# A change to a kernel

A Trainium2 kernel in raw Bass. Each change is traced through the code before it is run; then its result is given, and at the end why.

## The inputs

From the reference program:

~~~python
D_MODEL = 2048
BATCH = 1
SEQ = 256
DEPTH = 1
HEAD_DIM = 128
N_HEAD_SLOTS = 8
DILATED_GROUPS = ((128, 1), (512, 4), (2048, 16))
N_GROUPS = len(DILATED_GROUPS)
ATTN_WIDTH = N_HEAD_SLOTS * HEAD_DIM
POOL_WINDOWS = (2, 4, 8, 16)
N_POOL_GROUPS = len(POOL_WINDOWS)
POOL_WIDTH = D_MODEL // 2
POOL_GROUP = POOL_WIDTH // N_POOL_GROUPS
N_BRANCHES = 2
SPLIT_SIZES = (N_GROUPS * ATTN_WIDTH,
               N_GROUPS * ATTN_WIDTH,
               N_GROUPS * ATTN_WIDTH,
               ATTN_WIDTH,
               POOL_WIDTH,
               POOL_WIDTH,
               N_BRANCHES * D_MODEL)
IN_WIDTH = sum(SPLIT_SIZES)
DEEPNORM_ALPHA = (2.0 * DEPTH) ** 0.25
DEEPNORM_BETA = (8.0 * DEPTH) ** -0.25
LN_EPS = 1e-5
NEG_INF = -1e30
kernel_name = "hybrid_dilated_attn_pool_gated_deepnorm"
_drawn_inputs = setup_inputs
def setup_inputs(seed: int = 0) -> dict:
    key = jax.random.key(seed)
    ks = jax.random.split(key, 11)
    f32 = jnp.float32
    x = jax.random.normal(ks[0], (BATCH, SEQ, D_MODEL), f32)
    w_in = jax.random.normal(ks[1], (DEPTH, D_MODEL, IN_WIDTH), f32) * D_MODEL ** -0.5
    b_gate = jax.random.normal(ks[2], (DEPTH, N_BRANCHES * D_MODEL), f32) * 0.02
    w_pool = jax.random.normal(ks[3], (DEPTH, N_POOL_GROUPS, POOL_GROUP, POOL_GROUP), f32) * POOL_GROUP ** -0.5
    pool_scale = 1.0 + 0.02 * jax.random.normal(ks[4], (DEPTH, POOL_WIDTH), f32)
    w_proj_attn = jax.random.normal(ks[5], (DEPTH, ATTN_WIDTH, D_MODEL), f32) * ATTN_WIDTH ** -0.5 * DEEPNORM_BETA
    w_proj_pool = jax.random.normal(ks[6], (DEPTH, POOL_WIDTH, D_MODEL), f32) * POOL_WIDTH ** -0.5 * DEEPNORM_BETA
    w_out = jax.random.normal(ks[7], (DEPTH, D_MODEL, D_MODEL), f32) * D_MODEL ** -0.5 * DEEPNORM_BETA
    ln_gamma = 1.0 + 0.02 * jax.random.normal(ks[8], (DEPTH, D_MODEL), f32)
    ln_beta = 0.02 * jax.random.normal(ks[9], (DEPTH, D_MODEL), f32)
    return {"x": x, "w_in": w_in, "b_gate": b_gate, "w_pool": w_pool, "pool_scale": pool_scale,
            "w_proj_attn": w_proj_attn, "w_proj_pool": w_proj_pool, "w_out": w_out,
            "ln_gamma": ln_gamma, "ln_beta": ln_beta}
def setup_inputs(seed=0):
    import zlib
    import numpy as np
    out = dict(_drawn_inputs(seed))
    spreads = {}
    factors = {'b_gate': 8.0,
     'pool_scale': 8.0,
     'w_proj_attn': 3.109,
     'ln_gamma': 2.862,
     'ln_beta': 2.783}
    for name, (base, spread) in spreads.items():
        noise = np.random.default_rng([zlib.crc32(name.encode()), seed]).standard_normal(out[name].shape)
        drawn = base * np.exp(spread * noise) if base else spread * noise
        out[name] = __import__('jax').numpy.asarray(drawn.astype(out[name].dtype))
    for name, factor in factors.items():
        out[name] = (out[name] * factor).astype(out[name].dtype)
    return out
~~~

## The kernel

This version passes the check below. Parts that the changes do not touch are left out, as marked.

~~~python
from contextlib import ExitStack
import numpy as np
import concourse.bass as bass
from concourse import mybir
F32 = mybir.dt.float32
F32R = mybir.dt.float32r
ALU = mybir.AluOpType
ACT = mybir.ActivationFunctionType
P = 128
SEQ = 256
D_MODEL = 2048
HEADS = 8
HEAD_DIM = 128
DILATED = ((128, 1), (512, 4), (2048, 16))
GROUPS = len(DILATED)
POOL_WINDOWS = (2, 4, 8, 16)
POOL_GROUP = 256
POOL_WIDTH = D_MODEL // 2
POOL_TILES = POOL_WIDTH // P
POOL_STEPS = 4
POOL_COEFS = POOL_STEPS + 1
LN_EPS = 1e-5
ALPHA = 2.0 ** 0.25
SCALE = HEAD_DIM ** -0.5
NEG_INF = -1e30
TT = SEQ // P
KT = D_MODEL // P
OT = D_MODEL // P
HALF = KT // 2
CHUNK = KT * P
RING = 3
AHEAD = 2
WARM_UP = 10
PIECES = tuple((k, k + 2) for k in range(0, KT, 2))
ABREAST = RING
SIDE_BY_SIDE = 5
APART = (ABREAST - 1, ABREAST)
PIECE_COLS = SEQ + ABREAST * P
A_STEPS, A_CHUNKS = HEADS, 12
B_STEPS, B_CHUNKS = 4, 12
A_BANKED = A_CHUNKS - GROUPS
POOL_MAP = A_STEPS * A_CHUNKS
B_FIRST = POOL_MAP + 1
C_FIRST = B_FIRST + B_STEPS * B_CHUNKS
CHUNKS = C_FIRST + OT
BLOCK = 512
ROWS = 5
BLOCKS = D_MODEL // BLOCK
BLOCK_CHUNKS = OT // BLOCKS
BLOCK_KT = KT // BLOCK_CHUNKS
FROM = 1
V_FIRST, Z_ATTN, U_POOL, Z_POOL = 6, 9, 10, 11
SCORES_AFTER, SOFTMAX_SUM, PT_AFTER, PT_SPLIT = 6, 7, 8, 9
assert V_FIRST % RING == 0 and GROUPS == RING
KEYS = SEQ + (GROUPS - 1) * P
PT_BANKS = 2
PAD = 16
assert all(dilation % TT == 0 for _, dilation in DILATED[1:])
TOKENS = np.arange(SEQ).reshape(P, TT).T.reshape(-1)
def banked(n, j):
    if n == 0:
        return j - min(max(j - V_FIRST, 0), GROUPS)
    return A_STEPS * A_BANKED + n - B_FIRST + j
def banked_per(n):
    return A_BANKED if n == 0 else B_CHUNKS
def layer_kernel(nc, first_d, x_d, stream_d, bias_d, scale_d, gamma_d, rows_d, row_kind_d, ident_d, mask_d,
                 coef_d, inv_d, beta_d, out_d):
    with ExitStack() as ctx:
        def sem(name):
            return ctx.enter_context(nc.semaphore(name))
        def psum(name, shape):
            return ctx.enter_context(nc.psum_tensor(name, shape, F32))
        arena = ctx.enter_context(nc.sbuf_tensor("arena", [P, 206 * 256], F32))
        del arena
        base = nc.sbuf_base - 206 * 1024
        base = (base + 31) // 32 * 32
        def place(at, items):
            made = []
            for name, shape, dt in items:
                made.append(nc.alloc_sbuf_tensor_at(name, [P] + shape, dt, offset=at))
                at += 4 * int(np.prod(shape))
            return at, made
        at, (xt, w_raw, w_hi, w_lo, ident, coef, gate_bias, half_bias, pool_scale,
             nmax, smax, den, rden, stats, mv, rstd, shift_parts, shift,
             row_kind) = place(base, [
                 ("xt", [KT, 2, SEQ], F32R),
                 ("w_raw", [RING, CHUNK], F32), ("w_hi", [RING, CHUNK], F32R),
                 ("w_lo", [RING, CHUNK], F32R), ("ident", [P], F32),
                 ("coef", [POOL_TILES * POOL_COEFS], F32), ("gate_bias", [2 * OT], F32),
                 ("half_bias", [2 * OT], F32), ("pool_scale", [POOL_TILES], F32),
                 ("nmax", [8], F32), ("smax", [8], F32), ("den", [8], F32), ("rden", [8], F32),
                 ("stats", [TT, 2 * BLOCKS, 6], F32), ("mv", [TT, 8], F32), ("rstd", [8], F32),
                 ("shift_parts", [TT, 8], F32), ("shift", [8], F32),
                 ("row_kind", [8], F32)])
        at_ya = at
        at, (ya,) = place(at_ya, [("ya", [HEADS, 2, SEQ], F32R)])
        at_p = at
        at, (p_hi, p_lo) = place(at_p, [("p_hi", [POOL_TILES, SEQ], F32R),
                                        ("p_lo", [POOL_TILES, SEQ], F32R)])
        at_szp = at
        at, (szp, corr, gate_f, th_gate, gate, mixed_f, sum_f) = place(at, [
            ("szp", [POOL_TILES, SEQ], F32), ("corr", [2, SEQ], F32), ("gate_f", [2, SEQ], F32),
            ("th_gate", [2, SEQ], F32), ("gate", [2, SEQ], F32), ("mixed_f", [SEQ], F32),
            ("sum_f", [SEQ], F32)])
        at_phase = at
        end_a, (q_hi, q_lo, keys, v_hi, v_lo, mask, s_sb, pt, mixed_corr, silu_za,
                qk_f, u_pad, pool_a, pool_b, inv) = place(at_phase, [
                    ("q_hi", [GROUPS, SEQ], F32R), ("q_lo", [GROUPS, SEQ], F32R),
                    ("keys", [GROUPS, 2, SEQ], F32R),
                    ("v_hi", [TT, GROUPS * P], F32R),
                    ("v_lo", [TT, GROUPS * P], F32R), ("mask", [TT, KEYS], F32),
                    ("s_sb", [TT, KEYS], F32), ("pt", [PT_BANKS, 2, 512], F32R),
                    ("mixed_corr", [SEQ], F32), ("silu_za", [SEQ], F32),
                    ("qk_f", [2, SEQ], F32), ("u_pad", [PAD + SEQ], F32), ("pool_a", [PAD + SEQ], F32),
                    ("pool_b", [PAD + SEQ], F32), ("inv", [POOL_TILES, PAD], F32)])
        _, (first_raw,) = place(at_ya + 2048, [("first_raw", [KT * PIECE_COLS], F32)])
        assert at_ya + 2048 + KT * PIECE_COLS * 4 <= at_phase
        _, (zeros,) = place(at_ya, [("zeros", [512], F32R)])
        end_b, (yp, merged) = place(at_phase, [
            ("yp", [POOL_TILES, 2, SEQ], F32R), ("merged", [OT, 2, SEQ], F32R)])
        _, (yp_f,) = place(end_b - 2 * 2 * SEQ * 4, [("yp_f", [2, 2 * SEQ], F32)])
        _, (res,) = place(at_p, [("res", [TT, D_MODEL], F32)])
        _, (gamma, rows) = place(at_ya, [("gamma", [D_MODEL], F32), ("rows", [D_MODEL], F32)])
        _, (rows_hi, rows_signed) = place(at_phase, [
            ("rows_hi", [D_MODEL], F32), ("rows_signed", [D_MODEL], F32)])
        _, (shift_rows, row_parts) = place(at_szp, [
            ("shift_rows", [TT, P], F32R), ("row_parts", [D_MODEL], F32R)])
        _, (last_hi, last_lo, beta, shifted) = place(base, [
            ("last_hi", [CHUNK], F32R), ("last_lo", [CHUNK], F32R), ("beta", [D_MODEL], F32),
            ("shifted", [2, BLOCK], F32)])
        _, (corr_pair, pair_f) = place(at_szp, [("corr_pair", [2, SEQ], F32), ("pair_f", [2, SEQ], F32)])
        assert max(end_a, end_b) <= nc.sbuf_usable_end, (end_a, end_b, nc.sbuf_usable_end)
        proj_ps = psum("proj_ps", [P, 2, 512])
        attn_ps = psum("attn_ps", [P, 4 * 512])
        value_ps = psum("value_ps", [P, 512])
        mixed_ps = psum("mixed_ps", [P, 512])
        v_ps = (attn_ps[:, 1536:1536 + GROUPS * P], value_ps[:, 0:GROUPS * P])
        proj_pair = attn_ps[:, 0:1024].rearrange("p (b c) -> p b c", b=2)
        def block_sum(c, t):
            return (value_ps, mixed_ps)[t] if c % 2 == 0 else attn_ps[:, (2 + t) * 512:(3 + t) * 512]
        HALF_BLOCK = BLOCK // 2
        def last_sum(h):
            return attn_ps[:, 3 * 512:3 * 512 + HALF_BLOCK] if h == 0 else mixed_ps[:, 0:HALF_BLOCK]
        def norm_shift(c):
            return attn_ps[:, c * 512:(c + 1) * 512] if c < 2 else proj_ps[:, c - 2, :]
# ... lines 146 to 155 left out
        lo_split = sem("lo_split")
        chunk_done = sem("chunk_done")
# ... lines 158 to 160 left out
        bias_ready = sem("bias_ready")
# ... lines 162 to 173 left out
        mixed_free = sem("mixed_free")
        y_split = sem("y_split")
        pool_split = sem("pool_split")
        pool_ready = sem("pool_ready")
        yp_f_ready = sem("yp_f_ready")
        yp_hi_done = sem("yp_hi_done")
# ... lines 180 to 194 left out
        N_CONSTS = 6
        CONSTS = 16 * N_CONSTS
        block = ctx.enter_context(nc.Block())
        def piece_cols(q):
            return slice(PIECES[q][0] * P, PIECES[q][1] * P)
        def piece_raw(q):
            return first_raw[:, PIECES[q][0] * PIECE_COLS:PIECES[q][1] * PIECE_COLS]
        def piece_x(q):
            before, upto = PIECES[q]
            return piece_raw(q)[:, 0:(upto - before) * SEQ].rearrange("p (k s) -> p k s", s=SEQ)
        def piece_w(q):
            before, upto = PIECES[q]
            return piece_raw(q)[:, (upto - before) * SEQ:(upto - before) * PIECE_COLS].rearrange(
                "p (n c) -> p n c", n=ABREAST)
        def parts_of(q):
            return [slice(n, n + 1) for n in range(ABREAST)] if q == 0 else [slice(0, ABREAST)]
        def parts_done(n, q):
            return n + 1 if q == 0 else ABREAST + q
        def apart(j):
            return attn_ps[:, (j - APART[0]) * 512:(j - APART[0] + 1) * 512]
        def landed(eng, n, j, i, per):
            eng.wait_ge(raw_landed[(n + j) % RING], 16 * ((n + j) // RING) + i * (16 * per // RING))
        @block.sync
        def _(sp):
            def load(slot, chunk):
                sp.dma_start(w_raw[:, slot, :], stream_d[chunk, :, :]).then_inc(raw_landed[slot], 16)
            for q, (before, upto) in enumerate(PIECES):
                lies = slice(P * before * PIECE_COLS, P * upto * PIECE_COLS)
# ... lines 223 to 229 left out
            with sp.Fori(1, whole) as i:
                for j in range(RING):
                    sp.wait_ge(lo_split, i * (2 * RING) + 2 * (j + 1))
                    sp.dma_start(w_raw[:, j, :],
                                 stream_d[bass.ds(i * RING + (RING + j), 1), :, :]
                                 .rearrange("a p n -> (a p) n")).then_inc(raw_landed[j], 16)
            for n in range(RING * (whole + 1), CHUNKS):
                sp.wait_ge(lo_split, 2 * (n - RING + 1))
                load(n % RING, n)
            for n in range(TT * BLOCKS):
# ... lines 240 to 244 left out
        def _(pe):
            mm, turn = nc.tensor.matmul, nc.tensor.transpose
            ring_hi = w_hi[:, :, :].rearrange("p r c -> p (r c)")
            ring_lo = w_lo[:, :, :].rearrange("p r c -> p (r c)")
            def product(out, a_hi, a_lo, b_hi, b_lo, first=True, last=True):
                mm(out, a_hi, b_hi, start=first, stop=False)
                mm(out, a_hi, b_lo, start=False, stop=False)
                return mm(out, a_lo, b_hi, start=False, stop=last)
            def k_tile(bank, tile, slot, k, first, last):
                cols = slice(k * P, (k + 1) * P)
                mm(bank, w_hi[:, slot, cols], tile.rearrange("p a s -> p (a s)"), start=first, stop=False)
                return mm(bank[:, SEQ:2 * SEQ], w_lo[:, slot, cols], tile[:, 0, :], start=False, stop=last)
            def chunk(n, j, i, per, moving):
                slot = (n + j) % RING
                for half in range(2):
                    pe.wait_ge(lo_split, 2 * (n + j) + half + 1 + i * (2 * per))
                    for k in range(half * HALF, (half + 1) * HALF):
                        bank, tile, first, last = moving(k)
                        done = k_tile(bank, tile, slot, k, first, last)
                done.then_inc(chunk_done, 1)
            def next_bank(n, j, i):
                pe.wait_ge(proj_free, FROM + banked(n, j) + i * banked_per(n))
            def from_x(bank):
                return lambda k: (proj_ps[:, bank, :], xt[:, k, :, :], k == 0, k == KT - 1)
            def first_bank(n):
                return apart(n) if n in APART else proj_ps[:, n, :]
            def first_part(n, q):
                pe.wait_ge(x_lo_done, q + 1)
                pe.wait_ge(piece_lo_done, parts_done(n, q))
                for k in range(*PIECES[q]):
                    done = k_tile(first_bank(n), xt[:, k, :, :], n, k, k == 0, k == KT - 1)
                return done
            def first_chunks():
                for q in range(SIDE_BY_SIDE):
                    for n in range(ABREAST):
                        first_part(n, q)
                for n in range(ABREAST):
                    for q in range(SIDE_BY_SIDE, len(PIECES)):
                        done = first_part(n, q)
                    done.then_inc(chunk_done, 1)
            def scores(i):
                pe.wait_ge(qk_split, i * (2 * GROUPS) + 2 * GROUPS)
                pe.wait_ge(pt_split, FROM + i * PT_BANKS)
                for t in range(TT):
                    q = slice(t * P, (t + 1) * P)
                    out = attn_ps[:, t * 512:(t + 1) * 512].rearrange("p (a c) -> p a c", a=2)
                    for g in range(1, GROUPS):
                        cols = slice((g - 1) * P, g * P)
                        mm(out[:, :, cols], q_hi[:, g, q], keys[:, g, :, q], start=True, stop=False)
                        mm(out[:, 1, cols], q_lo[:, g, q], keys[:, g, 0, q], start=False, stop=True)
                for t in range(TT):
                    q = slice(t * P, (t + 1) * P)
                    done = product(attn_ps[:, 1024 + t * SEQ:1024 + (t + 1) * SEQ], q_hi[:, 0, q], q_lo[:, 0, q],
                                   keys[:, 0, 0, :], keys[:, 0, 1, :])
                done.then_inc(scores_ready, 1)
            def turn_probs(i):
                pe.wait_ge(consts_landed, CONSTS)
                pe.wait_ge(probs_ready, i * 2 + 2)
                for kt in range(TT):
                    for t in range(TT):
                        done = turn(attn_ps[:, kt * SEQ + t * P:kt * SEQ + (t + 1) * P],
                                    s_sb[:, t, kt * P:(kt + 1) * P], ident[:, :])
                done.then_inc(pt_ready, 1)
                for g in range(1, GROUPS):
                    for t in range(TT):
                        done = turn(attn_ps[:, g * SEQ + SEQ + t * P:g * SEQ + SEQ + (t + 1) * P],
                                    s_sb[:, t, (g + 1) * P:(g + 2) * P], ident[:, :])
                done.then_inc(pt_ready, 1)
            def values(j, i):
                n = V_FIRST + j
                pe.wait_ge(lo_split, 2 * n + 2 + i * (2 * A_CHUNKS))
                if j == 0:
                    pe.wait_ge(v_split, FROM + i * TT)
                before, upto = j * KT // GROUPS, (j + 1) * KT // GROUPS
                for k in range(before, upto):
# ... lines 320 to 324 left out
                    if j > 0 and k == before:
                        done.then_inc(chunk_done, 1)
                if j == GROUPS - 1:
                    done.then_inc(chunk_done, 1)
            def mix(i):
                pe.wait_ge(pt_split, FROM + i * PT_BANKS + PT_BANKS)
                pe.wait_ge(v_split, FROM + i * TT + TT)
                pe.wait_ge(mixed_free, FROM + i)
                out = mixed_ps[:, :].rearrange("p (a q) -> p a q", a=2)
                tiles = [(0, 0)] + [(g, kt) for g in range(1, GROUPS) for kt in range(TT)] + [(0, 1)]
                for g, kt in tiles:
                    v = slice(g * P, (g + 1) * P)
                    if g == 0:
                        queries, bank, cols = slice(0, SEQ), 0, slice(kt * SEQ, (kt + 1) * SEQ)
                    else:
                        queries, bank = slice(kt * P, (kt + 1) * P), 1
                        cols = slice((g - 1) * SEQ + kt * P, (g - 1) * SEQ + (kt + 1) * P)
                    mm(out[:, :, queries], v_hi[:, kt, v], pt[:, bank, :, cols],
                       start=(g, kt) == tiles[0], stop=False)
                    done = mm(out[:, 1, queries], v_lo[:, kt, v], pt[:, bank, 0, cols],
                              start=False, stop=(g, kt) == tiles[-1])
                done.then_inc(mixed_ready, 1)
            pe.wait_ge(zeros_ready, 1)
            for _ in range(WARM_UP):
                mm(mixed_ps[:, :], zeros[:, 0:P], zeros[:, :], start=True, stop=True)
            pe.sem_inc(chunk_done, FROM)
            def head(i, first):
                for j in range(A_CHUNKS):
                    if first and j < ABREAST:
                        if j == 0:
                            first_chunks()
                    elif V_FIRST <= j < V_FIRST + GROUPS:
                        values(j - V_FIRST, i)
                    elif first and j in APART:
                        chunk(0, j, i, A_CHUNKS, lambda k: (apart(ABREAST), xt[:, k, :, :], k == 0, k == KT - 1))
                    else:
                        chunk(0, j, i, A_CHUNKS, from_x(j % 2))
                    if not (first and j < ABREAST):
                        next_bank(0, j, i)
                    if j == SCORES_AFTER:
                        scores(i)
                    if j == PT_AFTER:
                        turn_probs(i)
                mix(i)
            head(0, True)
            with pe.Fori(1, A_STEPS) as i:
                head(i, False)
            pe.wait_ge(lo_split, 2 * POOL_MAP + 2)
            pe.wait_ge(pool_split, POOL_TILES)
            slot = POOL_MAP % RING
            for g in range(POOL_TILES // 2):
                for m in range(2):
                    for kk in range(2):
                        cols = slice((g * 2 + kk) * POOL_GROUP + m * P, (g * 2 + kk) * POOL_GROUP + (m + 1) * P)
                        last = product(attn_ps[:, g * 512 + m * SEQ:g * 512 + (m + 1) * SEQ],
                                       w_hi[:, slot, cols], w_lo[:, slot, cols],
                                       p_hi[:, 2 * g + kk, :], p_lo[:, 2 * g + kk, :],
                                       first=(kk == 0), last=(kk == 1))
                last.then_inc(pool_ready if g < POOL_TILES // 2 - 1 else chunk_done, 1)
            next_bank(B_FIRST, 0, 0)
            def from_y(k):
                bank, kk = k // HALF, k % HALF
                return (attn_ps[:, bank * 512:(bank + 1) * 512], (ya, yp)[bank][:, kk, :, :],
                        kk == 0, kk == HALF - 1)
            with pe.Fori(0, B_STEPS) as i:
                for j in range(B_CHUNKS):
                    bank = (B_FIRST + j) % 2
                    if j % 3 < 2:
                        chunk(B_FIRST, j, i, B_CHUNKS, from_x(bank))
                    else:
                        pe.wait_ge(y_split, HEADS)
                        pe.wait_ge(yp_split, POOL_TILES // 2)
                        chunk(B_FIRST, j, i, B_CHUNKS, from_y)
                    next_bank(B_FIRST, j, i)
            def out_weights(n, part):
                return (last_hi, last_lo)[part][:, :] if n == CHUNKS - 1 else (w_hi, w_lo)[part][:, n % RING, :]
            def out_products(n, kk, t):
                c, k = (n - C_FIRST) // BLOCK_CHUNKS, (n - C_FIRST) % BLOCK_CHUNKS * BLOCK_KT + kk
                cols, tokens = slice(kk * BLOCK, (kk + 1) * BLOCK), slice(t * P, (t + 1) * P)
                if k == 0 and c >= 2:
                    pe.wait_ge(rows_added, TT * (c - 2) + t + 1)
                return product(block_sum(c, t)[:, :], merged[:, k, 0, tokens], merged[:, k, 1, tokens],
                               out_weights(n, 0)[:, cols], out_weights(n, 1)[:, cols], k == 0, k == KT - 1)
            pe.wait_ge(merged_split, OT - 1)
            for n in range(C_FIRST, CHUNKS - BLOCK_CHUNKS):
                if n == C_FIRST + BLOCK_CHUNKS - 1:
                    pe.wait_ge(merged_split, OT)
                for kk in range(BLOCK_KT):
                    if kk % 2 == 0:
                        pe.wait_ge(lo_split, 2 * n + kk // 2 + 1)
                    for t in range(TT):
                        done = out_products(n, kk, t)
                done.then_inc(chunk_done, 1)
            for n in range(CHUNKS - BLOCK_CHUNKS, CHUNKS):
                for kk in range(BLOCK_KT):
                    if kk % 2 == 0:
                        pe.wait_ge(lo_split, 2 * n + kk // 2 + 1)
                    done = out_products(n, kk, 0)
            done.then_inc(first_rows_done, 1)
# ... lines 424 to 435 left out
            for c in range(1, BLOCKS):
                mm(norm_shift(c)[:, :], shift_rows[0:ROWS, 1, :], row_parts[0:ROWS, c * BLOCK:(c + 1) * BLOCK],
                   start=True, stop=True).then_inc(norm_shift_ready, 1)
        @block.scalar
        def _(act):
            activation = nc.scalar.activation
            def hi_part(slot, half):
                cols = slice(half * HALF * P, (half + 1) * HALF * P)
                activation(w_hi[:, slot, cols], w_raw[:, slot, cols], ACT.Copy).then_inc(hi_split, 1)
            def split_hi(n, j, i, per):
                landed(act, n, j, i, per)
                if n or j >= RING or per:
                    act.wait_ge(chunk_done, FROM + n + j - AHEAD + i * per)
                for half in range(2):
                    hi_part((n + j) % RING, half)
            def correction(n, j, i, per, pair=False, own_bank=False):
                act.wait_ge(chunk_done, FROM + n + j + 1 + i * per)
                if pair:
                    act.wait_ge(proj_free, FROM + banked(n, j) - 2 + i * banked_per(n))
                    activation(corr_pair[:, :, :], proj_pair[:, :, SEQ:2 * SEQ], ACT.Copy).then_inc(act_evac, 1)
                else:
                    b = (n + j) % 2
                    source = (apart(j) if own_bank else proj_ps[:, b, :])[:, SEQ:2 * SEQ]
                    activation(corr[:, b, :], source, ACT.Copy).then_inc(act_evac, 1)
                act.wait_ge(proj_free, FROM + banked(n, j) + i * banked_per(n))
            for q, (before, upto) in enumerate(PIECES):
                act.wait_ge(piece_landed[q], 16)
                activation(xt[:, before:upto, 0, :], piece_x(q), ACT.Copy).then_inc(x_hi_done, 1)
                for n in parts_of(q):
                    activation(w_hi[:, n, piece_cols(q)], piece_w(q)[:, n, :], ACT.Copy).then_inc(piece_hi_done, 1)
            act.sem_inc(hi_split, 2 * ABREAST)
            def exp_probs(i):
                act.wait_ge(max_ready, i + 1)
                for t in range(TT):
                    activation(s_sb[:, t, :], s_sb[:, t, :], ACT.Exp, bias=nmax[:, t:t + 1], scale=SCALE,
                               accum_out=den[:, t:t + 1]).then_inc(exp_done, 1)
            def v_hi_parts(i):
                act.wait_ge(chunk_done, FROM + V_FIRST + GROUPS + i * A_CHUNKS)
                for t in range(TT):
                    activation(v_hi[:, t, :], v_ps[t][:, :], ACT.Copy).then_inc(v_hi_done, 1)
            def head(i, first):
                for j in range(A_CHUNKS):
                    if j == SOFTMAX_SUM:
                        exp_probs(i)
                    if j == PT_SPLIT:
                        for b in range(PT_BANKS):
                            act.wait_ge(pt_ready, i * PT_BANKS + b + 1)
                            activation(pt[:, b, 0, :], attn_ps[:, b * 512:(b + 1) * 512],
                                       ACT.Copy).then_inc(pt_hi_done, 1)
                    if not first or j > 0:
                        split_hi(0, j + AHEAD, i, A_CHUNKS)
                    if j == V_FIRST + GROUPS - 1:
                        v_hi_parts(i)
                    if j == Z_ATTN:
                        act.wait_ge(proj_free, FROM + banked(0, j) + i * A_BANKED)
                    if not V_FIRST <= j < V_FIRST + GROUPS:
                        correction(0, j, i, A_CHUNKS, own_bank=first and j in APART)
                    if j in (Z_ATTN, Z_POOL):
                        act.wait_ge(proj_free, FROM + banked(0, j) + 1 + i * A_BANKED)
                        z = int(j == Z_POOL)
                        activation(th_gate[:, z, :], gate_f[:, z, :], ACT.Tanh, scale=0.5).then_inc(tanh_done, 1)
                act.wait_ge(mixed_ready, i + 1)
                activation(mixed_corr[:, :], mixed_ps[:, SEQ:2 * SEQ], ACT.Copy).then_inc(mixed_corr_done, 1)
            head(0, True)
            with act.Fori(1, A_STEPS) as i:
                head(i, False)
            split_hi(POOL_MAP, AHEAD, 0, 0)
            act.wait_ge(chunk_done, FROM + POOL_MAP + 1)
            act.dma_start(res[:, :, :], x_d).then_inc(tail_landed, 16)
            for g in range(POOL_TILES // 2):
                act.wait_ge(yp_f_ready, g + 1)
                activation(yp[:, 2 * g:2 * g + 2, 0, :],
                           yp_f[:, g % 2, :].rearrange("p (m s) -> p m s", m=2), ACT.Copy).then_inc(yp_hi_done, 1)
            act.wait_ge(bias_ready, 1)
            with act.Fori(0, B_STEPS) as i:
                for j in range(B_CHUNKS):
                    split_hi(B_FIRST, j + AHEAD, i, B_CHUNKS)
                    correction(B_FIRST, j, i, B_CHUNKS, pair=j % 3 == 2)
                    if j % 3 < 2:
                        act.wait_ge(proj_free, FROM + banked(B_FIRST, j) + 1 + i * B_CHUNKS)
                        activation(th_gate[:, j % 3, :], gate_f[:, j % 3, :], ACT.Tanh,
                                   bias=half_bias[:, bass.ds(i * 4 + ((j % 3) * OT + j // 3), 1)],
                                   scale=0.5).then_inc(tanh_done, 1)
            act.wait_ge(chunk_done, FROM + C_FIRST)
            act.dma_start(gamma[:, :], gamma_d).then_inc(tail_landed, 16)
            act.dma_start(beta[:, :], beta_d).then_inc(tail_landed, 16)
            act.dma_start(rows[0:ROWS, :], rows_d).then_inc(tail_landed, 16)
            act.dma_start(row_kind[0:ROWS, 0:2], row_kind_d).then_inc(tail_landed, 16)
            whole = (OT - AHEAD) // RING
            with act.Fori(0, whole) as i:
                for j in range(RING):
                    split_hi(C_FIRST, j + AHEAD, i, RING)
            for e in range(whole * RING + AHEAD, OT - 1):
                split_hi(C_FIRST, e, 0, 0)
            landed(act, CHUNKS - 1, 0, 0, 0)
            for half in range(2):
                cols = slice(half * HALF * P, (half + 1) * HALF * P)
                activation(last_hi[:, cols], w_raw[:, (CHUNKS - 1) % RING, cols], ACT.Copy).then_inc(hi_split, 1)
            activation(rstd[:, 4:5], ident[:, 0:1], ACT.Sqrt)
            for t in range(TT):
                act.wait_ge(var_ready, t + 1)
                activation(rstd[:, t:t + 1], mv[:, t, 2:3], ACT.Sqrt).then_inc(std_ready, 1)
            act.wait_ge(row_turned, 1)
            activation(shift_rows[0:ROWS, 1, :], value_ps[0:ROWS, 0:P], ACT.Copy).then_inc(shift_rows_ready, 1)
        @block.vector
        def _(dve):
            tt, ts = nc.vector.tensor_tensor, nc.vector.tensor_scalar
            stt, copy = nc.vector.scalar_tensor_tensor, nc.vector.tensor_copy
            class Chain:
                count, per, i = 0, 0, 0
                def ready(self):
                    dve.wait_ge(vec, self.count + (self.i * self.per if self.per else 0))
                def add(self, ins):
                    ins.then_inc(vec, 1)
                    self.count += 1
                def link(self, ins):
                    self.add(ins)
                    self.ready()
            chain = Chain()
            for counted in (proj_free, pt_split, v_split, mixed_free):
                dve.sem_inc(counted, FROM)
            def lo_part(slot, half):
                cols = slice(half * HALF * P, (half + 1) * HALF * P)
                tt(w_lo[:, slot, cols], w_raw[:, slot, cols], w_hi[:, slot, cols].bitcast(F32),
                   ALU.subtract).then_inc(lo_split, 1)
            def split_lo(n, j, i, per):
                slot = (n + j) % RING
                for half in range(2):
                    dve.wait_ge(hi_split, 2 * (n + j) + half + 1 + i * (2 * per))
                    lo_part(slot, half)
            def halves_summed(dst, n, j, i, own_bank=False):
                dve.wait_ge(act_evac, banked(n, j) + 1 + i * banked_per(n))
                source = (apart(j) if own_bank else proj_ps[:, (n + j) % 2, :])[:, 0:SEQ]
                tt(dst, source, corr[:, (n + j) % 2, :], ALU.add).then_inc(proj_free, 1)
            def freed(n, j, i):
                dve.wait_ge(proj_free, FROM + banked(n, j) + 1 + i * banked_per(n))
            nc.vector.memset(zeros[:, :].bitcast(F32), 0.0).then_inc(zeros_ready, 1)
            for q, (before, upto) in enumerate(PIECES):
# ... lines 574 to 576 left out
                for n in parts_of(q):
                    dve.wait_ge(piece_hi_done, parts_done(n.stop - 1 if q == 0 else 0, q))
                    tt(w_lo[:, n, piece_cols(q)], piece_w(q)[:, n, :],
                       w_hi[:, n, piece_cols(q)].bitcast(F32), ALU.subtract).then_inc(piece_lo_done, 1)
            dve.sem_inc(lo_split, 2 * ABREAST)
            for pad in (u_pad, pool_a, pool_b):
                chain.add(nc.vector.memset(pad[:, 0:PAD], 0.0))
            chain.ready()
            def sigmoid(z, count, i, per):
                dve.wait_ge(tanh_done, count + i * per)
                chain.link(ts(gate[:, z, :], th_gate[:, z, :], 0.5, 0.5, ALU.mult, ALU.add))
            def masked_max(i):
# ... lines 589 to 604 left out
                chain.link(tt(smax[:, 0:TT], smax[:, 0:TT], smax[:, TT:2 * TT], ALU.max))
                ts(nmax[:, 0:2], smax[:, 0:2], -SCALE, None, ALU.mult).then_inc(max_ready, 1)
            def normalise(i):
                dve.wait_ge(exp_done, i * 2 + 2)
                chain.link(nc.vector.reciprocal(rden[:, 0:2], den[:, 0:2]))
                for t in range(TT):
                    ts(s_sb[:, t, :], s_sb[:, t, :], rden[:, t:t + 1], None, ALU.mult).then_inc(probs_ready, 1)
            def pool(h):
                src = u_pad
# ... lines 614 to 625 left out
                chain.link(copy(hi, in_halves(sum_f[:, :])))
                tt(lo, in_halves(sum_f[:, :]), hi.bitcast(F32), ALU.subtract).then_inc(pool_split, 1)
            def in_halves(row):
                return row.rearrange("p (n a) -> p a n", a=TT)
            def tile_of(t, tile):
                return t[:, bass.ds(tile, 1), :].rearrange("p a s -> p (a s)")
            def split(src, parts, tile, signal):
                both = parts[:, bass.ds(tile, 1), :, :].rearrange("p a b s -> p (a b) s")
                chain.link(copy(both[:, 0, :], src))
                tt(both[:, 1, :], src, both[:, 0, :].bitcast(F32), ALU.subtract).then_inc(signal, 1)
            per_a = 28
            start_a = chain.count
            def head(i, first):
                for j in range(A_CHUNKS):
                    if j == SOFTMAX_SUM:
                        normalise(i)
                    if j == PT_SPLIT:
                        for b in range(PT_BANKS):
                            dve.wait_ge(pt_hi_done, i * PT_BANKS + b + 1)
                            tt(pt[:, b, 1, :], attn_ps[:, b * 512:(b + 1) * 512],
                               pt[:, b, 0, :].bitcast(F32), ALU.subtract).then_inc(pt_split, 1)
                    if j == Z_POOL:
                        freed(0, U_POOL, i)
                        pool(i)
                    if not first or j > 0:
                        split_lo(0, j + AHEAD, i, A_CHUNKS)
                    if j < V_FIRST:
                        g = j // 2
                        hi, lo = ((q_hi[:, g, :], q_lo[:, g, :]), (keys[:, g, 0, :], keys[:, g, 1, :]))[j % 2]
                        halves_summed(qk_f[:, j % 2, :], 0, j, i, own_bank=first and j in APART)
                        freed(0, j, i)
                        chain.link(copy(hi, qk_f[:, j % 2, :]))
                        tt(lo, qk_f[:, j % 2, :], hi.bitcast(F32),
                           ALU.subtract).then_inc(qk_split, 1)
                    if j == SCORES_AFTER:
                        masked_max(i)
                    if j == Z_ATTN:
                        halves_summed(gate_f[:, 0, :], 0, j, i)
                        sigmoid(0, 1, i, 2)
                        chain.add(tt(silu_za[:, :], gate_f[:, 0, :], gate[:, 0, :], ALU.mult))
                    if j == V_FIRST + GROUPS - 1:
                        for t in range(TT):
                            dve.wait_ge(v_hi_done, i * TT + t + 1)
                            tt(v_lo[:, t, :], v_ps[t][:, :], v_hi[:, t, :].bitcast(F32),
                               ALU.subtract).then_inc(v_split, 1)
                    if j == U_POOL:
                        dve.wait_ge(act_evac, banked(0, j) + 1 + i * banked_per(0))
                        main, rest = (row.rearrange("p (a n) -> p a n", a=TT)
                                      for row in (proj_ps[:, j % 2, 0:SEQ], corr[:, j % 2, :]))
                        tt(in_halves(u_pad[:, PAD:PAD + SEQ]), main, rest, ALU.add).then_inc(proj_free, 1)
                    if j == Z_POOL:
                        halves_summed(gate_f[:, 1, :], 0, j, i)
                        sigmoid(1, 2, i, 2)
                        chain.add(stt(out=tile_of(szp, i), in0=gate_f[:, 1, :],
                                      scalar=pool_scale[:, bass.ds(i, 1)], in1=gate[:, 1, :],
                                      op0=ALU.mult, op1=ALU.mult))
                dve.wait_ge(mixed_corr_done, i + 1)
                tt(mixed_f[:, :], mixed_ps[:, 0:SEQ], mixed_corr[:, :], ALU.add).then_inc(mixed_free, 1)
                dve.wait_ge(mixed_free, FROM + i + 1)
                chain.link(tt(mixed_f[:, :], mixed_f[:, :], silu_za[:, :], ALU.mult))
                split(mixed_f[:, :], ya, i, y_split)
            head(0, True)
            assert chain.count - start_a == per_a, chain.count - start_a
            chain.count, chain.per = start_a, per_a
            with dve.Fori(1, A_STEPS) as i:
                chain.i = i
                head(i, False)
            assert chain.count - start_a == per_a, chain.count - start_a
            chain.count, chain.per = start_a + per_a * A_STEPS, 0
            split_lo(POOL_MAP, AHEAD, 0, 0)
            ts(half_bias[:, :], gate_bias[:, :], 0.5, None, ALU.mult).then_inc(bias_ready, 1)
            for g in range(POOL_TILES // 2):
                if g < POOL_TILES // 2 - 1:
                    dve.wait_ge(pool_ready, g + 1)
                else:
                    dve.wait_ge(chunk_done, FROM + POOL_MAP + 1)
                if g >= 2:
                    dve.wait_ge(yp_split, g - 1)
                tt(yp_f[:, g % 2, :], attn_ps[:, g * 512:(g + 1) * 512],
                   szp[:, 2 * g:2 * g + 2, :].rearrange("p a s -> p (a s)"), ALU.mult).then_inc(yp_f_ready, 1)
                if g % 2 == 1:
                    for b in (g - 1, g):
                        dve.wait_ge(yp_hi_done, b + 1)
                        tt(yp[:, 2 * b:2 * b + 2, 1, :], yp_f[:, b % 2, :].rearrange("p (m s) -> p m s", m=2),
                           yp[:, 2 * b:2 * b + 2, 0, :].bitcast(F32), ALU.subtract).then_inc(yp_split, 1)
            per_b = 4 * 5
            start_b = chain.count
            with dve.Fori(0, B_STEPS) as i:
                chain.i, chain.per = i, per_b
                for j in range(B_CHUNKS):
                    split_lo(B_FIRST, j + AHEAD, i, B_CHUNKS)
                    tanhs = 2 * A_STEPS + j // 3 * 2
                    if j % 3 < 2:
                        if j % 3 == 1:
                            sigmoid(0, tanhs + 1, i, 2 * B_STEPS)
                        halves_summed(gate_f[:, j % 3, :], B_FIRST, j, i)
                    else:
                        sigmoid(1, tanhs + 2, i, 2 * B_STEPS)
                        dve.wait_ge(act_evac, banked(B_FIRST, j) + 1 + i * B_CHUNKS)
                        tt(pair_f[:, :, :], proj_pair[:, :, 0:SEQ], corr_pair[:, :, :],
                           ALU.add).then_inc(proj_free, 1)
                        freed(B_FIRST, j, i)
                        chain.link(tt(pair_f[:, :, :], pair_f[:, :, :], gate[:, :, :], ALU.mult))
                        chain.link(tt(sum_f[:, :], pair_f[:, 0, :], pair_f[:, 1, :], ALU.add))
                        split(sum_f[:, :], merged, i * 4 + j // 3, merged_split)
            assert chain.count - start_b == per_b, chain.count - start_b
            chain.count, chain.per = start_b + per_b * B_STEPS, 0
            def add_rows(c, t):
                at = res[:, t, c * BLOCK:(c + 1) * BLOCK]
                stt(out=at, in0=at, scalar=ALPHA, in1=block_sum(c, t)[:, :],
                    op0=ALU.mult, op1=ALU.add).then_inc(rows_added, 1)
            def statistics(c, t):
                dve.wait_ge(rows_added, TT * c + t + 1)
                chain.add(nc.vector.bn_stats(stats[:, t, c, :], res[:, t, c * BLOCK:(c + 1) * BLOCK]))
            def times_gamma(c, t):
                at = res[:, t, c * BLOCK:(c + 1) * BLOCK]
                chain.add(tt(at, at, gamma[:, c * BLOCK:(c + 1) * BLOCK], ALU.mult))
            def last_half(h):
                cols = slice((BLOCKS - 1) * BLOCK + h * HALF_BLOCK, (BLOCKS - 1) * BLOCK + (h + 1) * HALF_BLOCK)
                at = res[:, 1, cols]
                dve.wait_ge(last_rows_done, h + 1)
                stt(out=at, in0=at, scalar=ALPHA, in1=last_sum(h), op0=ALU.mult, op1=ALU.add).then_inc(rows_added, 1)
                dve.wait_ge(rows_added, TT * (BLOCKS - 1) + 1 + h + 1)
                chain.add(nc.vector.bn_stats(stats[:, 1, BLOCKS - 1 + h, :], at))
                if h == 1:
                    variance(1)
                chain.ready()
                chain.add(tt(at, at, gamma[:, cols], ALU.mult))
            def variance(t):
                chain.ready()
                chain.link(nc.vector.bn_aggr(mv[:, t, 0:2], stats[:, t, 0:BLOCKS + t, :].rearrange("p a s -> p (a s)")))
                ts(mv[:, t, 2:3], mv[:, t, 1:2], LN_EPS, None, ALU.add).then_inc(var_ready, 1)
            def token_rstd(t):
                dve.wait_ge(std_ready, t + 1)
                chain.add(nc.vector.reciprocal(rstd[:, 2 + t:3 + t], rstd[:, t:t + 1]))
            def token_shift(t, parts):
                chain.ready()
                for out in (shift[:, t:t + 1], shift_parts[:, t, 0:1].bitcast(F32R),
                            shift_parts[:, t, 1:2].bitcast(F32R))[0:3 if parts else 1]:
                    chain.add(stt(out=out, in0=mv[:, t, 0:1], scalar=-1.0, in1=rstd[:, 2 + t:3 + t],
                                  op0=ALU.mult, op1=ALU.mult))
                chain.ready()
            def normalise_here(t, c):
                cols = slice(c * BLOCK, (c + 1) * BLOCK)
                at = res[:, t, cols]
                chain.link(stt(out=shifted[:, c % 2, :], in0=gamma[:, cols], scalar=shift[:, t:t + 1],
                               in1=beta[:, cols], op0=ALU.mult, op1=ALU.add))
                stt(out=at, in0=at, scalar=rstd[:, 2 + t:3 + t], in1=shifted[:, c % 2, :],
                    op0=ALU.mult, op1=ALU.add).then_inc(out_ready, 1)
            def normalise_rows(t, c):
                dve.wait_ge(norm_shift_ready, c)
                at = res[:, t, c * BLOCK:(c + 1) * BLOCK]
                stt(out=at, in0=at, scalar=rstd[:, 2 + t:3 + t], in1=norm_shift(c)[:, :],
                    op0=ALU.mult, op1=ALU.add).then_inc(out_ready, 1)
            def split_rows():
                chain.link(copy(rows_hi[0:ROWS, :].bitcast(F32R), rows[0:ROWS, :]))
                chain.link(ts(rows_signed[0:ROWS, :], rows_hi[0:ROWS, :], row_kind[0:ROWS, 1:2], None, ALU.mult))
                stt(out=row_parts[0:ROWS, :], in0=rows[0:ROWS, :], scalar=row_kind[0:ROWS, 0:1],
                    in1=rows_signed[0:ROWS, :], op0=ALU.mult, op1=ALU.add).then_inc(rows_split, 1)
            chain.link(nc.vector.memset(shift_parts[:, :, :], 1.0))
            for e in range(OT - 1):
                if e + AHEAD < OT - 1:
                    split_lo(C_FIRST, e + AHEAD, 0, 0)
                if e + AHEAD == OT - 1:
                    for half in range(2):
                        cols = slice(half * HALF * P, (half + 1) * HALF * P)
                        dve.wait_ge(hi_split, 2 * (CHUNKS - 1) + half + 1)
                        tt(last_lo[:, cols], w_raw[:, (CHUNKS - 1) % RING, cols], last_hi[:, cols].bitcast(F32),
                           ALU.subtract).then_inc(lo_split, 1)
                if e % BLOCK_CHUNKS == BLOCK_CHUNKS - 1:
                    c = e // BLOCK_CHUNKS
                    dve.wait_ge(chunk_done, FROM + C_FIRST + e + 1)
                    dve.wait_ge(tail_landed, 16 * 5)
                    for t in range(TT):
# ... lines 800 to 826 left out
def _mask():
    t, s = TOKENS[:, None], TOKENS[None, :]
    rows = []
    for tile in range(TT):
        own = slice(tile * P, (tile + 1) * P)
        parts = []
        for g, (window, dilation) in enumerate(DILATED):
            sees = (s <= t) & (t - s <= window) & ((t - s) % dilation == 0)
            m = np.where(sees, 0.0, NEG_INF).astype(np.float32)
            parts.append(m[own] if g == 0 else m[own, own])
        rows.append(np.concatenate(parts, axis=1))
    return np.ascontiguousarray(np.stack(rows, axis=1))
def _pool_tables():
    coef = np.zeros((POOL_TILES, POOL_COEFS), np.float32)
    inv = np.zeros((POOL_TILES, PAD), np.float32)
    for tile in range(POOL_TILES):
        w = POOL_WINDOWS[tile * P // POOL_GROUP]
        coef[tile, :int(np.log2(w))] = 1.0
        coef[tile, POOL_STEPS] = 1.0 / w
        inv[tile] = 1.0 / np.minimum(np.arange(1, PAD + 1), w).astype(np.float32)
    return (np.ascontiguousarray(np.broadcast_to(coef.reshape(1, -1), (P, POOL_TILES * POOL_COEFS))),
            np.ascontiguousarray(np.broadcast_to(inv.reshape(1, POOL_TILES, PAD), (P, POOL_TILES, PAD))))
def _tiles(w):
    k, n = w.shape
    return w.reshape(k // P, P, n // P, P).transpose(2, 1, 0, 3)
def _stream(w_in, w_pool, w_proj_attn, w_proj_pool, w_out):
    cols = _tiles(w_in)
# ... lines 854 to 870 left out
    last = w_out.reshape(BLOCK_CHUNKS, BLOCK_KT, P, BLOCKS, BLOCK).transpose(3, 0, 2, 1, 4)
# ... lines 872 to 878 left out
def _first(xt, stream):
    parts = [xt.transpose(1, 0, 2)] + [stream[n].reshape(P, KT, P) for n in range(ABREAST)]
    return np.concatenate([np.concatenate([part[:, before:upto].reshape(P, -1) for part in parts], axis=1).reshape(-1)
                           for before, upto in PIECES])
def kernel(x, w_in, b_gate, w_pool, pool_scale, w_proj_attn, w_proj_pool, w_out, ln_gamma, ln_beta):
# ... lines 884 to 908 left out
    args = [nc.dram_tensor(k, v.shape, mybir.dt.from_np(v.dtype), kind="ExternalInput").ap()
            for k, v in arrays.items()]
    args.append(nc.dram_tensor("out_rows", (TT, P, D_MODEL), F32, kind="ExternalOutput").ap())
# ... lines 912 to 917 left out
~~~

## The check

Each version is built for the chip and then run in the instruction-level simulator with its race detector on. The run must end, and the outputs must be finite and agree with the reference within bounds. A version can fail by a data race, a semaphore race, a deadlock, NaN or inf, wrong values, a read of memory that it has not written, or a refusal by the build. The simulator fills memory that was never written with NaN and refuses most reads of bytes that still belong to an earlier tile.

## Change 1, to the kernel above

~~~diff
--- before.py
+++ after.py
@@ -55,6 +55,7 @@
 KEYS = SEQ + (GROUPS - 1) * P
 PT_BANKS = 2
 PAD = 16
+LINE = 512
 assert all(dilation % TT == 0 for _, dilation in DILATED[1:])
 TOKENS = np.arange(SEQ).reshape(P, TT).T.reshape(-1)
 def banked(n, j):
@@ -92,9 +93,10 @@
                  ("stats", [TT, 2 * BLOCKS, 6], F32), ("mv", [TT, 8], F32), ("rstd", [8], F32),
                  ("shift_parts", [TT, 8], F32), ("shift", [8], F32),
                  ("row_kind", [8], F32)])
-        at_ya = at
+        at_ya = at + (base - at) % LINE
+        skew = LINE - (at_ya - at)
         at, (ya,) = place(at_ya, [("ya", [HEADS, 2, SEQ], F32R)])
-        at_p = at
+        at_p = at + skew
         at, (p_hi, p_lo) = place(at_p, [("p_hi", [POOL_TILES, SEQ], F32R),
                                         ("p_lo", [POOL_TILES, SEQ], F32R)])
         at_szp = at
@@ -116,7 +118,7 @@
         _, (first_raw,) = place(at_ya + 2048, [("first_raw", [KT * PIECE_COLS], F32)])
         assert at_ya + 2048 + KT * PIECE_COLS * 4 <= at_phase
         _, (zeros,) = place(at_ya, [("zeros", [512], F32R)])
-        end_b, (yp, merged) = place(at_phase, [
+        end_b, (yp, merged) = place(at_phase + (base - at_phase) % LINE, [
             ("yp", [POOL_TILES, 2, SEQ], F32R), ("merged", [OT, 2, SEQ], F32R)])
         _, (yp_f,) = place(end_b - 2 * 2 * SEQ * 4, [("yp_f", [2, 2 * SEQ], F32)])
         _, (res,) = place(at_p, [("res", [TT, D_MODEL], F32)])
@@ -348,6 +350,19 @@
             for _ in range(WARM_UP):
                 mm(mixed_ps[:, :], zeros[:, 0:P], zeros[:, :], start=True, stop=True)
             pe.sem_inc(chunk_done, FROM)
+            def pool_map():
+                pe.wait_ge(lo_split, 2 * POOL_MAP + 2)
+                pe.wait_ge(pool_split, POOL_TILES)
+                slot = POOL_MAP % RING
+                for g in range(POOL_TILES // 2):
+                    for m in range(2):
+                        for kk in range(2):
+                            cols = slice((g * 2 + kk) * POOL_GROUP + m * P, (g * 2 + kk) * POOL_GROUP + (m + 1) * P)
+                            last = product(attn_ps[:, g * 512 + m * SEQ:g * 512 + (m + 1) * SEQ],
+                                           w_hi[:, slot, cols], w_lo[:, slot, cols],
+                                           p_hi[:, 2 * g + kk, :], p_lo[:, 2 * g + kk, :],
+                                           first=(kk == 0), last=(kk == 1))
+                    last.then_inc(pool_ready if g < POOL_TILES // 2 - 1 else chunk_done, 1)
             def head(i, first):
                 for j in range(A_CHUNKS):
                     if first and j < ABREAST:
@@ -365,22 +380,14 @@
                         scores(i)
                     if j == PT_AFTER:
                         turn_probs(i)
+            head(0, True)
+            mix(0)
+            with pe.Fori(1, A_STEPS - 1) as i:
+                head(i, False)
                 mix(i)
-            head(0, True)
-            with pe.Fori(1, A_STEPS) as i:
-                head(i, False)
-            pe.wait_ge(lo_split, 2 * POOL_MAP + 2)
-            pe.wait_ge(pool_split, POOL_TILES)
-            slot = POOL_MAP % RING
-            for g in range(POOL_TILES // 2):
-                for m in range(2):
-                    for kk in range(2):
-                        cols = slice((g * 2 + kk) * POOL_GROUP + m * P, (g * 2 + kk) * POOL_GROUP + (m + 1) * P)
-                        last = product(attn_ps[:, g * 512 + m * SEQ:g * 512 + (m + 1) * SEQ],
-                                       w_hi[:, slot, cols], w_lo[:, slot, cols],
-                                       p_hi[:, 2 * g + kk, :], p_lo[:, 2 * g + kk, :],
-                                       first=(kk == 0), last=(kk == 1))
-                last.then_inc(pool_ready if g < POOL_TILES // 2 - 1 else chunk_done, 1)
+            head(A_STEPS - 1, False)
+            pool_map()
+            mix(A_STEPS - 1)
             next_bank(B_FIRST, 0, 0)
             def from_y(k):
                 bank, kk = k // HALF, k % HALF
@@ -494,11 +501,15 @@
                         act.wait_ge(proj_free, FROM + banked(0, j) + 1 + i * A_BANKED)
                         z = int(j == Z_POOL)
                         activation(th_gate[:, z, :], gate_f[:, z, :], ACT.Tanh, scale=0.5).then_inc(tanh_done, 1)
+            def mix_correction(i):
                 act.wait_ge(mixed_ready, i + 1)
                 activation(mixed_corr[:, :], mixed_ps[:, SEQ:2 * SEQ], ACT.Copy).then_inc(mixed_corr_done, 1)
             head(0, True)
-            with act.Fori(1, A_STEPS) as i:
+            mix_correction(0)
+            with act.Fori(1, A_STEPS - 1) as i:
                 head(i, False)
+                mix_correction(i)
+            head(A_STEPS - 1, False)
             split_hi(POOL_MAP, AHEAD, 0, 0)
             act.wait_ge(chunk_done, FROM + POOL_MAP + 1)
             act.dma_start(res[:, :, :], x_d).then_inc(tail_landed, 16)
@@ -506,6 +517,7 @@
                 act.wait_ge(yp_f_ready, g + 1)
                 activation(yp[:, 2 * g:2 * g + 2, 0, :],
                            yp_f[:, g % 2, :].rearrange("p (m s) -> p m s", m=2), ACT.Copy).then_inc(yp_hi_done, 1)
+            mix_correction(A_STEPS - 1)
             act.wait_ge(bias_ready, 1)
             with act.Fori(0, B_STEPS) as i:
                 for j in range(B_CHUNKS):
@@ -679,19 +691,24 @@
                         chain.add(stt(out=tile_of(szp, i), in0=gate_f[:, 1, :],
                                       scalar=pool_scale[:, bass.ds(i, 1)], in1=gate[:, 1, :],
                                       op0=ALU.mult, op1=ALU.mult))
+            def gated_mix(i):
                 dve.wait_ge(mixed_corr_done, i + 1)
                 tt(mixed_f[:, :], mixed_ps[:, 0:SEQ], mixed_corr[:, :], ALU.add).then_inc(mixed_free, 1)
                 dve.wait_ge(mixed_free, FROM + i + 1)
                 chain.link(tt(mixed_f[:, :], mixed_f[:, :], silu_za[:, :], ALU.mult))
                 split(mixed_f[:, :], ya, i, y_split)
             head(0, True)
+            gated_mix(0)
             assert chain.count - start_a == per_a, chain.count - start_a
             chain.count, chain.per = start_a, per_a
-            with dve.Fori(1, A_STEPS) as i:
+            with dve.Fori(1, A_STEPS - 1) as i:
                 chain.i = i
                 head(i, False)
+                gated_mix(i)
             assert chain.count - start_a == per_a, chain.count - start_a
-            chain.count, chain.per = start_a + per_a * A_STEPS, 0
+            chain.count, chain.i = start_a, A_STEPS - 1
+            head(A_STEPS - 1, False)
+            chain.ready()
             split_lo(POOL_MAP, AHEAD, 0, 0)
             ts(half_bias[:, :], gate_bias[:, :], 0.5, None, ALU.mult).then_inc(bias_ready, 1)
             for g in range(POOL_TILES // 2):
@@ -708,6 +725,9 @@
                         dve.wait_ge(yp_hi_done, b + 1)
                         tt(yp[:, 2 * b:2 * b + 2, 1, :], yp_f[:, b % 2, :].rearrange("p (m s) -> p m s", m=2),
                            yp[:, 2 * b:2 * b + 2, 0, :].bitcast(F32), ALU.subtract).then_inc(yp_split, 1)
+            gated_mix(A_STEPS - 1)
+            assert chain.count - start_a == per_a, chain.count - start_a
+            chain.count, chain.per = start_a + per_a * A_STEPS, 0
             per_b = 4 * 5
             start_b = chain.count
             with dve.Fori(0, B_STEPS) as i:
~~~

### Trace

**Step 1. The hunks.**
1. Adds `LINE = 512`.
2. `at_ya` is rounded up to a 512-byte phase of `base`; `at_p` gets `skew`. This moves `ya`, `p_hi`, `p_lo`, `szp` and every later tensor.
3. `yp` and `merged` start at `at_phase + (base - at_phase) % LINE`.
4. PE: defines `pool_map()`, which touches `attn_ps` banks 0..3, `pool_ready` and `chunk_done`.
5. PE: `mix` leaves `head`. For trip 7 the order becomes `head(7)`, `pool_map()`, `mix(7)`.
6. ACT: `mix_correction(i)` is split out. Trip 7's call comes after the four `yp` high copies.
7. DVE: `gated_mix(i)` is split out. Trip 7's call comes after the pool results. Chain bookkeeping is changed and a `chain.ready()` added.

**Step 2. The layout in bytes from `base`.**
`xt` takes 32768 and the three weight rings 73728. The small tensors take 512+160+128+128+32+128+384+64+32+64+32+32 = 1696, giving `at` = 108192. Modulo 512 that is 160, so the pad is 352, `at_ya` = 108544 and `skew` = 160. `ya` ends at 124928 and `at_p` = 125088. The two p tensors end at 141472, `szp` at 149664, the four pairs at 157856, and `mixed_f` with `sum_f` at 159904 = `at_phase`.
The remainder of 159904 is 160, so `yp` starts at 160256. With 16384 for `yp` and 32768 for `merged`, `end_b` = 209408. The arena reserved 210944 from `nc.sbuf_base`, less at most 31 bytes of rounding, so it fits in that reservation. `first_raw` ends at 108544+2048+40960 = 151552, below 159904, so its assertion holds. All offsets are multiples of 4, which is legal for fp32 operands.

**Step 3. `pool_map` against readers of `attn_ps`.**
Does dropping `mix(7)`'s waits on `pt_split` and `v_split` from in front of `pool_map` expose a bank? Banks 0 and 1 are read by the `pt` copies at j = 9, and bank 3 by the value split at j = 8. ACT's reads are awaited by DVE through `pt_hi_done` and `v_hi_done`. DVE's reads sit before `pool(7)` at j = 11 and before the last `split_lo` calls. `pool_map` waits for `pool_split` 8, which only `pool(7)` supplies. The Trainium skill's PSUM page describes the VectorE queue as strict FIFO, and the VectorE page says that the next op does not start until the pipe empties, except where an instruction is not held. That leans on in-order completion rather than an explicit count. Between lie many chained operations, each waiting for a completion, so an old read still in flight is not plausible. No strong suspicion remains here, though the order is indirect.

**Step 4. Could the new order deadlock?**
For trip 7, `pool_map` needs `lo_split` 2*96+2 = 194. Chunk 96 is split at j = 10 of `head(7)`, because 84+10+2 = 96, so nothing waits for the mix. ACT's `split_hi(POOL_MAP, AHEAD, 0, 0)` handles chunk 98 and waits for `chunk_done` FROM+96, meaning chunk 95 is done. `head(7)` supplies that. `mix(7)` needs `pt_split` FROM+16, `v_split` FROM+16 and `mixed_free` FROM+7; the last comes from `gated_mix(6)`. ACT's yp copies need `yp_f_ready` 1..4, and DVE feeds those before its own `gated_mix(7)`. `mixed_ready` 8 then releases ACT, and `mixed_corr_done` 8 releases DVE. No cycle exists.

**Step 5. The chain count.**
In `head(7)`, `chain.i` = 7 and `per` = 28, so waits read count + 196. Trips 0..6 contributed exactly 7*28. The pool section adds nothing to `vec`. `gated_mix(7)` completes the 28, the assertion holds, and the count becomes start + 224. The B loop then starts from the same number as before.

**Step 6. What `mix(7)` still reads once the pool results are being written.**
`mix(7)` reads `v_hi`, `v_lo` and `pt`, all placed from `at_phase`. Offsets relative to `at_phase` are: `q_hi` 0, `q_lo` 3072, `keys` 6144, `v_hi` 12288..15360, `v_lo` 15360..18432, `mask` to 22528, `s_sb` to 26624, `pt` 26624..34816, `mixed_corr` to 35840, `silu_za` to 36864, and the end at 42688.
`yp` uses the same base plus 352, at 2048 bytes per tile. Tile 5 covers 10592..12640, tile 6 12640..14688, and tile 7 14688..16736.
So tiles 6 and 7 lie on `v_hi` and the front of `v_lo`, and tile 5's last 352 bytes also lie on `v_hi`. `yp_f` occupies 45408..49504, clear of phase A; `pt`, `mixed_corr` and `silu_za` overlap only `merged`, written later.

**Step 7. Does any line order these writes after `mix(7)`?**
ACT writes `yp[:, 2 * g:2 * g + 2, 0, :]` after `act.wait_ge(yp_f_ready, g + 1)`. For g = 3, DVE's `yp_f` operation waits for `chunk_done` FROM+POOL_MAP+1. The increment is attached to the last matmul of `pool_map()`, which now precedes `mix(7)`.
For g = 2 the source is `pool_ready` 3, earlier still. Tile 5 = 2*2+1 gets its high half at 10592..11616 and its low half at 11616..12640, so DVE's low write reaches `v_hi`. DVE's write for b = 3 likewise waits only for `yp_hi_done`. The only waits on the mix are `mixed_ready` in `mix_correction(A_STEPS - 1)` and `mixed_corr_done` in `gated_mix(A_STEPS - 1)`, and both come after all the yp writes in their streams.
`mix(7)` itself waits for nothing from the yp work. PE's reads of `v_hi[:, kt, v]` and `v_lo[:, kt, v]` are therefore unordered with ACT and DVE writes of those bytes. In the version before, `mix(7)` stood ahead of `pool_map()` on PE, where MATMULs complete in program order, so `chunk_done` covered its reads.

**Step 8. Remaining places.**
The DMA into `res` covers exactly `p_hi` and `p_lo` and waits for `pool_map` to end; `mix(7)` reads neither. `ya[7]` is written by the late `gated_mix`, and `from_y` waits for `y_split` 8. `mixed_ps` is not touched by `pool_map`. These stay ordered.

**Step 9. Forecast.**
The fault is the missing order between `mix(7)`'s value reads and the `yp` writes over the same SBUF bytes. It is absent from the waits on every schedule, and a race detector should report it before any output comparison. If the yp writes win, values would also be wrong, but that is met later. Space, chain counts and progress look sound. The expected result is a data race.

Verdict before the run: it fails with a data race (chance of passing: 4 in 100).

### Result

The version failed with a data race.

~~~text
RaceCondition: Single-core race (core 0)
WRITE(yp_95) without proper synchronization with prior op READ(v_hi_81) which is PE instruction #3391, but this WRITE is only synchronized with PE instructions through #3390.
Prior Instruction I-1746 :  PE Matmult wait:S[mixed_free]>=8 out=[dt.float32@mixed_ps_set:[[512, 128], [1, 512]]] in=[dt.float32r@pt_85_set:[[2048, 128], [512, 2], [1, 256]], dt.float32r@v_hi_81_set:[[768, 128], [1, 128]]] start_tensor_calc=True stop_tensor_calc=False tile_size=(128, 128) tile_position=(0, 0) 
Current Instruction I-3135 : ACT Activation wait:S[yp_f_ready]>=4 out=[dt.float32r@yp_95_set+3072:[[4096, 128], [512, 2], [1, 256]]] in=[dt.float32@yp_f_97_set+512:[[1024, 128], [1, 512]], 0, 1, 0] func=ActivationFunctionType.Copy  update:S[yp_hi_done]++1
~~~

## Trying a fix

Step 7 found this. ACT's write, yp_95 at +3072 elements (tile 6), is ordered only through PE #3390, `pool_map()`'s last matmul; `mix(7)`'s read of v_hi_81 is #3391. Placing `v_hi` and `v_lo` past `yp` removes the overlap and keeps the late mix.

~~~diff
--- before.py
+++ after.py
@@ -106,11 +106,11 @@
             ("sum_f", [SEQ], F32)])
         at_phase = at
-        end_a, (q_hi, q_lo, keys, v_hi, v_lo, mask, s_sb, pt, mixed_corr, silu_za,
+        end_a, (q_hi, q_lo, keys, mask, s_sb, v_hi, v_lo, pt, mixed_corr, silu_za,
                 qk_f, u_pad, pool_a, pool_b, inv) = place(at_phase, [
                     ("q_hi", [GROUPS, SEQ], F32R), ("q_lo", [GROUPS, SEQ], F32R),
                     ("keys", [GROUPS, 2, SEQ], F32R),
+                    ("mask", [TT, KEYS], F32), ("s_sb", [TT, KEYS], F32),
                     ("v_hi", [TT, GROUPS * P], F32R),
-                    ("v_lo", [TT, GROUPS * P], F32R), ("mask", [TT, KEYS], F32),
-                    ("s_sb", [TT, KEYS], F32), ("pt", [PT_BANKS, 2, 512], F32R),
+                    ("v_lo", [TT, GROUPS * P], F32R), ("pt", [PT_BANKS, 2, 512], F32R),
                     ("mixed_corr", [SEQ], F32), ("silu_za", [SEQ], F32),
                     ("qk_f", [2, SEQ], F32), ("u_pad", [PAD + SEQ], F32), ("pool_a", [PAD + SEQ], F32),
~~~

`v_hi` and `v_lo` now span 20480..26624 from `at_phase`; `yp` ends at 16736, and `pt` and the total stay put. `yp` newly covers `mask` and 352 bytes of `s_sb`, whose last uses precede `max_ready` and `pool_map()`. `merged` now covers the values, but is written after `gated_mix(7)`, hence after `mixed_ready`. No count changes. A later hidden fault is the remaining risk; a pass is likely. Chance of passing: 90 in 100.

The patched version passed the check.

The pass confirms that with `v_hi` and `v_lo` beyond `yp` the check finds no race; the patched version was not run on a chip. It cures the fault: the shared bytes are gone, the one low write that reached `v_hi` from tile 5 included. No order is added and nothing of the change is given up. The try's claim on the last use of `mask` rests on left-out lines 589 to 604.

## Why change 1 failed

The deciding rule comes from code and message: an increment covers its engine's work only up to the instruction that carries it. Before the change the mix stood ahead of that instruction, and the Trainium skill's TensorE page says that MATMULs complete in program order, so its reads were covered. A chip has the same unordered accesses and could feed `yp` data to the mix; not run.

The trace in hindsight. Step 7 decided it and step 6 supplied the overlap; both hold.

Step 3 rested on in-order completion and on `pool`, whose lines are partly left out, and it did not treat bank 2, which `masked_max` likely reads in its left-out lines. The patched version keeps `pool_map()` before `mix(7)` and passes, which settles those doubts for the checker only.

The pass also supports steps 4 and 5, since the patch leaves every wait, every increment and the order of the PE, ACT and DVE streams as they were. It supports the totals of step 2, because the two value tensors only change places with `mask` and `s_sb` and `pt` keeps its offset. The offsets of `v_hi`, `v_lo`, `mask` and `s_sb` in step 6 do not hold for the patched version.

To carry over. When a block of reads is moved behind the instruction whose semaphore used to cover it, list every writer that aliases those bytes and check that each is still ordered, directly or through other engines' waits, after the last moved read, or place the tensors so that no such writer is left.
